# A change to a kernel

A Trainium2 kernel in raw Bass. Each change is traced through the code before it is run; then its result is given, and at the end why.

## The inputs

From the reference program:

~~~python
D_MODEL = 2048
BATCH = 1
SEQ = 512
DEPTH = 1
D_MIX = D_MODEL
N_MIXERS = 4
D_GROUP = D_MIX // N_MIXERS
HEAD_DIM = 128
N_HEADS = D_GROUP // HEAD_DIM
CHUNK = 128
CONV_WIDTH = 3
POOL_WINDOWS = (2, 4, 8, 16)
N_POOL = len(POOL_WINDOWS)
D_IN_PROJ = D_GROUP + 2 * D_GROUP + 3 * D_GROUP + D_GROUP
N_EXPERT_GROUPS = 4
EXPERTS_PER_GROUP = 8
N_EXPERTS = N_EXPERT_GROUPS * EXPERTS_PER_GROUP
TOP_K = 2
D_EXPERT = 768
MOE_BLOCK = 128
EPS = 1e-6
kernel_name = "hybrid_fourier_sgu_conv_pool_hmoe_encoder"
_drawn_inputs = setup_inputs
def setup_inputs(seed: int = 0) -> dict:
    key = jax.random.key(seed)
    ks = jax.random.split(key, 20)
    f32 = jnp.float32
    L = DEPTH
    def nrm(k, shape, scale):
        return jax.random.normal(k, shape, f32) * scale
    return {
        "x": nrm(ks[0], (BATCH, SEQ, D_MODEL), 1.0),
        "mix_norm": 1.0 + nrm(ks[1], (L, D_MODEL), 0.02),
        "w_in": nrm(ks[2], (L, D_MODEL, D_IN_PROJ), D_MODEL ** -0.5),
        "w_fourier": nrm(ks[3], (L, D_GROUP, D_GROUP), D_GROUP ** -0.5),
        "w_spatial": nrm(ks[4], (L, N_HEADS, CHUNK, CHUNK), CHUNK ** -0.5),
        "b_spatial": 1.0 + nrm(ks[5], (L, N_HEADS, CHUNK), 0.1),
        "conv_w": nrm(ks[6], (L, CONV_WIDTH, D_GROUP), CONV_WIDTH ** -0.5),
        "w_pool": nrm(ks[7], (L, N_POOL, HEAD_DIM, HEAD_DIM), HEAD_DIM ** -0.5),
        "pool_scale": 1.0 + nrm(ks[8], (L, D_GROUP), 0.1),
        "out_norm": 1.0 + nrm(ks[9], (L, N_MIXERS, D_GROUP), 0.02),
        "w_out": nrm(ks[10], (L, D_MIX, D_MODEL), D_MIX ** -0.5),
        "ffn_norm": 1.0 + nrm(ks[11], (L, D_MODEL), 0.02),
        "w_group": nrm(ks[12], (L, D_MODEL, N_EXPERT_GROUPS), D_MODEL ** -0.5),
        "b_group": nrm(ks[13], (L, N_EXPERT_GROUPS), 0.01),
        "w_router": nrm(ks[14], (L, D_MODEL, N_EXPERTS), D_MODEL ** -0.5),
        "b_router": nrm(ks[15], (L, N_EXPERTS), 0.01),
        "w_gate": nrm(ks[16], (L, N_EXPERTS, D_MODEL, D_EXPERT), D_MODEL ** -0.5),
        "w_up": nrm(ks[17], (L, N_EXPERTS, D_MODEL, D_EXPERT), D_MODEL ** -0.5),
        "w_down": nrm(ks[18], (L, N_EXPERTS, D_EXPERT, D_MODEL), D_EXPERT ** -0.5),
        "final_norm": 1.0 + nrm(ks[19], (D_MODEL,), 0.02),
    }
def setup_inputs(seed=0):
    import zlib
    import numpy as np
    out = dict(_drawn_inputs(seed))
    spreads = {}
    factors = {'ffn_norm': 2.684, 'b_group': 5.406, 'b_router': 6.74, 'final_norm': 2.912}
    for name, (base, spread) in spreads.items():
        noise = np.random.default_rng([zlib.crc32(name.encode()), seed]).standard_normal(out[name].shape)
        drawn = base * np.exp(spread * noise) if base else spread * noise
        out[name] = __import__('jax').numpy.asarray(drawn.astype(out[name].dtype))
    for name, factor in factors.items():
        out[name] = (out[name] * factor).astype(out[name].dtype)
    return out
~~~

## The kernel

This version passes the check below. Parts that the changes do not touch are left out, as marked.

~~~python
from contextlib import ExitStack
import concourse.bass as bass
import numpy as np
from concourse import mybir
F32 = mybir.dt.float32
F32R = mybir.dt.float32r
I32 = mybir.dt.int32
U32 = mybir.dt.uint32
ALU = mybir.AluOpType
ACT = mybir.ActivationFunctionType
AX = mybir.AxisListType
P = 128
T = 512
D = 2048
DG = 512
HD = 128
NH = DG // HD
NT = T // P
KT = D // P
# ... lines 20 to 23 left out
PAD = 8
POOLW = T + 2 * PAD
G = 4
# ... lines 27 to 38 left out
UK = 4
NU = KT // UK
CHUNKS = (0, 2, 1, 6, 4, 5, 3)
GROUPS = (0, 1, 3, 2)
FOURIER, SPATIAL, POOLING, CONV = range(4)
IN_UNITS = NCH * NU
UNITS = IN_UNITS + NT * NU
RAW = 3
# ... lines 47 to 54 left out
HALF = D // 2
LAST = ((0, 0, 3), (0, 3, 6), (1, 0, 3), (1, 3, 5), (1, 5, 6))
SUMS = ((0, 0), (0, 1), (0, 2), (0, 3), (1, 0), (1, 1), (1, 2), (1, 3))
ADDS = ((0, 0), (0, 1), (0, 2), (0, 3), (1, 0), (1, 1), (1, 2), (1, 3))
TAIL = tuple((E - 2 + b, part) for b in (0, 1) for part in range(4)) + tuple((E - 2 + b, part) for b in (0, 1) for part in (4, 5))
def added(c, t):
    return ADDS.index((c, t)) + 1
def nth_tile(n):
# ... lines 63 to 71 stand in the diff
            return ctx.enter_context(nc.semaphore(name))
        KB = 256
        R = 32 * KB
        with ExitStack() as first:
            _, split_h, split_w0, split_w1 = [first.enter_context(nc.sbuf_tensor(f"split_{name}", [P, R], F32R))
# ... lines 77 to 79 left out
        ps = ctx.enter_context(nc.psum_tensor("banks", [P, 8, 512], F32))
        x2_dram = nc.dram_tensor("x2_rows", (T, D), F32).ap()
        def at(off, *dims):
            n = int(np.prod(dims))
            r = min(off // R, 4)
            off -= r * R
            v = regions[r][:, off:off + n]
            if len(dims) == 2:
                v = v.rearrange("p (a b) -> p a b", a=dims[0])
            if len(dims) == 3:
                v = v.rearrange("p (a b c) -> p a b c", a=dims[0], b=dims[1])
            if len(dims) == 4:
                v = v.rearrange("p (a b c d) -> p a b c d", a=dims[0], b=dims[1], c=dims[2])
            return v
# ... lines 94 to 99 stand in the diff
        raw = [at(RAWS + s * 8 * KB, UK, DG) for s in range(RAW)]
# ... lines 101 to 121 stand in the diff
        conv_a = at(ZE, T + 2)
        conv_t = at(ZE + 514, T)
        rc = at(ZF, NH, T)
        o = SM
        ident = at(o, P); o += P
        mean_w = at(o, P); o += P
        ones = at(o, P); o += P
        before = at(o, P); o += P
        rstd_x = at(o, T)
# ... lines 131 to 133 left out
        cols = at(o, NCOL); o += NCOL
        bias36 = at(o, G + E); o += G + E
        lg = at(o, NT, G + E); o += NT * (G + E)
        gain_pk = at(o, KT); o += KT
        edges = at(o, NH, 2, PAD); o += NH * 2 * PAD
        row_slot = [at(o, P), at(CD, P)]; o += P
        stat = at(o, 24); o += 24
        part = at(o, NT, 4); o += 4 * NT
# ... lines 142 to 210 left out
        win_v = w_in[0].rearrange("(k p) n -> p k n", p=P)
        wout_v = w_out[0].rearrange("(k p) n -> p k n", p=P)
        x2_v = x2_dram.rearrange("(t p) n -> p t n", p=P)
        wg_v = w_gate[0].rearrange("e (p k) n -> e p k n", k=KT)
# ... lines 215 to 226 stand in the diff
        final_landed = sem("final_landed")
        tile_landed = [sem(f"tile_landed{s}") for s in range(RING + 1)]
        last_landed = [sem(f"last_landed{k}") for k in range(len(LAST))]
        last_down, last_hi, last_lo = sem("last_down"), sem("last_hi"), sem("last_lo")
        last_sum, last_added, f_redone, f_pre = sem("last_sum"), sem("last_added"), sem("f_redone"), sem("f_pre")
# ... lines 232 to 253 stand in the diff
        x2_sq, x2_rms = sem("x2_sq"), sem("x2_rms")
        x2_saved = [sem("x2_saved0"), sem("x2_saved1")]
# ... lines 256 to 277 left out
        def _(sp):
            def raw_unit(u):
                c, q = divmod(u, NU)
                if u < IN_UNITS:
                    src = win_v[:, q * UK:(q + 1) * UK, CHUNKS[c] * DG:(CHUNKS[c] + 1) * DG]
                else:
                    n, g = c - NCH, GROUPS[q]
                    src = wout_v[:, g * UK:(g + 1) * UK, n * DG:(n + 1) * DG]
# ... lines 286 to 310 stand in the diff
                t = GROUPS[nth]
                sp.wait_ge(y_hi_split, NH * (nth + 1))
                sp.wait_ge(y_lo_split, NH * (nth + 1))
                sp.dma_start(x_sb[:, t, :], x_v[:, t, :]).then_inc(x_back[t], 16)
# ... lines 315 to 317 left out
            sp.dma_start(wr[:, :, 0:G], w_group[0].rearrange("(k p) n -> p k n", p=P)).then_inc(router_landed, 16)
            sp.dma_start(wr[:, :, G:], w_router[0].rearrange("(k p) n -> p k n", p=P)).then_inc(router_landed, 16)
            sp.dma_start(bias36[:, 0:G], b_group.to_broadcast([P, G])).then_inc(router_landed, 16)
            sp.dma_start(bias36[:, G:], b_router.to_broadcast([P, E])).then_inc(router_landed, 16)
# ... lines 322 to 330 left out
            def weight(expert, part, slot, landed):
                if part < 4:
                    src = (wg_v, wu_v)[part // 2]
                    q = part % 2
                    sp.dma_start(ring_gu[slot], src[expert, :, q * QK:(q + 1) * QK, :]).then_inc(landed, 16)
                else:
                    sp.dma_start(ring_down[slot], wdn_v[expert, part - 4]).then_inc(landed, 16)
# ... lines 338 to 340 left out
            def save_columns(n):
                sp.wait_ge(x2_stored, NT * n + NT)
                sp.dma_start(x2_v[:, :, n * 512:(n + 1) * 512], x_sb[:, :, n * 512:(n + 1) * 512]).then_inc(x2_saved[0], 16)
# ... lines 344 to 408 left out
        def _(pool):
# ... lines 410 to 466 left out
            g.iota(tokens, [[1, T]], -NOBODY, 0, allow_small_or_imprecise_dtypes=True).then_inc(tokens_ready, 1)
# ... lines 468 to 476 left out
            pool.wait_ge(w_used, UNITS)
# ... lines 478 to 492 left out
            for t in range(NT):
                pool.wait_ge(last_added, added(0, t))
                g.tensor_tensor(gained[:, t, :], x_sb[:, t, 0:FINAL], final_row[:, 0:FINAL], ALU.mult).then_inc(f_gained, 1)
# ... lines 496 to 547 stand in the diff
                    a.activation(sq[nth][:, m, :], yT[:, group * NH + m, :], ACT.Square).then_inc(sq_ready, 1)
            def rms(nth, bank):
                ae.wait_ge(ms_ps, nth + 1)
                if nth > 1:
                    ae.wait_ge(y_normed, NH * (nth - 1))
                a.activation(rstd[nth % 2], ps[:, bank, :], ACT.Sqrt, bias=eps).then_inc(rms_ready, 1)
            def split_high(nth):
                ae.wait_ge(w_used, IN_UNITS - NU + nth + 1)
                for m in range(NH):
# ... lines 557 to 563 stand in the diff
                a.activation(yT[:, m, :], ps[:, m, :], ACT.Copy).then_inc(yf_stored, 1)
            squares(FOURIER, 0, yf_stored, 0)
            squares(SPATIAL, 1, mix_stored, 0)
            rms(FOURIER, 4)
            rms(SPATIAL, 5)
            for m in range(NH):
                ae.wait_ge(pool_ps, m + 1)
                a.activation(yT[:, 12 + m, :], ps[:, m, :], ACT.Copy, scale=cols[:, C_SCALE + m:C_SCALE + m + 1])\
                    .then_inc(pool_stored, 1)
            squares(POOLING, 3, pool_stored, 0)
            rms(POOLING, 4)
# ... lines 575 to 581 stand in the diff
                j = NT * n + t
# ... lines 583 to 585 left out
                a.activation(junk2[j % 2], x_sb[:, t, n * 512:(n + 1) * 512], ACT.Square,
                             accum_out=part[:, t, n:n + 1]).then_inc(x2_sq, 1)
# ... lines 588 to 602 left out
            a.activation(stat[:, 16:20], stat[:, 12:16], ACT.Sqrt, bias=eps, scale=1.0 / D).then_inc(x2_rms, 1)
            ae.wait_ge(x2_rms, 3)
            ae.wait_ge(exp_in, 1)
            for t in range(NT):
                a.activation(lgm[:, t, :], lgm[:, t, :], ACT.Exp, scale=stat[:, 20 + t:21 + t]).then_inc(exp_out, 1)
            ae.wait_ge(exp_in, 2)
            for t in range(NT):
                a.activation(v4[:, 5, t:t + 1], v4[:, 5, t:t + 1], ACT.Exp, scale=stat[:, 20 + t:21 + t]).then_inc(exp_out, 1)
# ... lines 611 to 664 left out
            def rms_last(t):
                ae.wait_ge(last_added, max(added(0, t), added(1, t)))
                if t < NT - 1:
                    src, junk_t, pre = x_sb[:, t, HALF:], junk3[3 + t], stat[:, 16 + t:17 + t]
                else:
                    src, junk_t, pre = x_sb[:, t, :], junk4, eps
                a.activation(junk_t, src, ACT.Square, accum_out=stat[:, t:t + 1]).then_inc(f_sq, 1)
                ae.wait_ge(f_sq, t + 1)
                a.activation(stat[:, NT + t:NT + t + 1], stat[:, t:t + 1], ACT.Sqrt, bias=pre, scale=1.0 / D).then_inc(f_rms, 1)
            def scale_rest(t):
                ae.wait_ge(f_gained, t + 1)
                ae.wait_ge(f_rinv, t + 1)
                a.activation(x_sb[:, t, 0:FINAL], gained[:, t, :], ACT.Copy, scale=stat[:, 8 + t:9 + t]).then_inc(out_rest_ready, 1)
# ... lines 678 to 686 left out
            scale_rest(3)
# ... lines 688 to 706 stand in the diff
                return mm
            def w_in_unit(u):
                if u > 1:
                    pe.wait_ge(w_ready, u + 1)
                if u % NU < NU - 1:
# ... lines 712 to 725 stand in the diff
                            mm.then_inc(z_ps, 1)
                mm.then_inc(w_used, 1)
            def w_in_pass(kk, w, h):
                for m in range(4):
# ... lines 730 to 738 stand in the diff
                w_in_pass(kk, w_hi, h_hi)
                pe.wait_ge(ht_lo, kk + 1)
# ... lines 741 to 763 stand in the diff
                    pe.wait_ge(ab_stored, s - 1)
                for h in range(NH):
                    c = (h % 2) * 2 * HD
                    mm = t_.matmul(ps[:, 2 * (s % 2) + h // 2, c:c + 2 * HD], z_parity[:, h, s // 2, :, s % 2], dfth,
                                   start=True, stop=True)
                mm.then_inc(ab_ps, 1)
            def seq_dft(h, bank):
                for r in (0, 1):
                    half = ps[:, bank, r * (T // 2):(r + 1) * (T // 2)]
                    for c in (0, 1):
                        for a in (0, 1):
                            s = 2 * a + r
# ... lines 776 to 786 stand in the diff
                                   start=(k == 0), stop=(k == NH - 1))
# ... lines 788 to 808 stand in the diff
            head_dft(0)
            head_dft(1)
            w_in_unit(5)
            head_dft(2)
            head_dft(3)
            w_in_unit(6)
# ... lines 815 to 817 left out
            seq_dft(1, 1)
# ... lines 819 to 844 stand in the diff
            w_in_unit(13)
# ... lines 846 to 851 stand in the diff
            pe.wait_ge(mix_biased, NH)
# ... lines 853 to 866 stand in the diff
            for u in (21, 22, 23):
# ... lines 868 to 874 stand in the diff
            def out_step(u, kk, t):
                n, q = divmod(u - IN_UNITS, NU)
                k, s, rows_t = q * UK + kk, u % 2, slice(t * P, (t + 1) * P)
                for y, w in ((y_hi, w_hi), (y_hi, w_lo), (y_lo, w_hi)):
                    mm = t_.matmul(ps[:, 4 * ((n + 1) % 2) + t, :], y[:, k, rows_t], w[s][:, kk, :],
                                   start=(k == 0 and y is y_hi and w is w_hi), stop=(k == KT - 1 and y is y_lo))
                return mm
            def out_unit(u):
                n, q = divmod(u - IN_UNITS, NU)
                pe.wait_ge(w_ready, u + 1)
                if q < NU - 1:
                    for kk in range(UK):
                        if n == 0:
                            pe.wait_ge(y_lo_split, UK * q + kk + 1)
                        for t in range(NT):
                            mm = out_step(u, kk, t)
                else:
                    if n == 0:
                        pe.wait_ge(y_lo_split, KT)
                    for t in range(NT):
                        for kk in range(UK):
                            mm = out_step(u, kk, t)
                        mm.then_inc(*((xo_ps, 1) if t < NT - 1 else (w_used, 1)))
# ... lines 898 to 902 left out
                mm.then_inc(w_used, 1)
# ... lines 904 to 1020 left out
            def down_last(pieces):
                for piece in pieces:
                    c, first, last = LAST[piece]
# ... lines 1024 to 1073 left out
            def landed(n):
# ... lines 1075 to 1111 left out
            with pe.If(n_over > 0):
# ... lines 1113 to 1116 left out
                with pe.Fori(PAIRS, PAIRS + OVER_PAIRS) as i:
                    pe.wait_ge(comb_added, i * 8)
                    plan(i)
                    for b in (0, 1):
                        transpose_rows(i, b)
                        pe.wait_ge(hte_ready, i * 4 + (2 * b + 2))
                        for part in range(PARTS):
# ... lines 1124 to 1127 left out
                            pe.wait_ge(over_landed[part], i * 32 + (16 * (b + 1) - 32 * PAIRS))
# ... lines 1129 to 1138 left out
        def _(ve):
            v = nc.vector
            done = 0
            def then(ins):
                nonlocal done
# ... lines 1144 to 1155 stand in the diff
                if u >= 2:
                    ve.wait_ge(w_used, u - 1)
                v.tensor_copy(w_hi[u % 2], raw[u % RAW]).then_inc(w_hi_ready, 1)
            def chunk_done(c, m):
                if m < 3:
                    ve.wait_ge(z_ps, 3 * c + m + 1)
                else:
                    ve.wait_ge(w_used, NU * (c + 1))
            def store_z(c):
                for m in range(NH):
# ... lines 1166 to 1172 stand in the diff
            split_high(1)
            low_h(5)
            low_h(6)
            low_h(7)
            split_high(2)
# ... lines 1178 to 1193 stand in the diff
            split_high(5)
            def store_ab(s):
                ve.wait_ge(ab_ps, s + 1)
                bank = 2 * (s % 2)
                v.tensor_copy(ab[:, s].rearrange("p (a b) c -> p a (b c)", a=2), ps[:, bank:bank + 2, :])\
                    .then_inc(ab_stored, 1)
            def store_ft(h):
                ve.wait_ge(ft_ps, h + 1)
                bank = (0, 1, 4, 5)[h]
                v.tensor_copy(fT[:, h, T // 2:], ps[:, bank, T // 2:]).then_inc(ft_odd, 1)
                ve.wait_ge(ft_odd, h + 1)
                v.tensor_tensor(fT[:, h, 0:T // 2], ps[:, bank, 0:T // 2], fT[:, h, T // 2:], ALU.add).then_inc(ft_even, 1)
# ... lines 1206 to 1212 left out
            store_ab(2)
            store_ab(3)
# ... lines 1215 to 1234 stand in the diff
                v.tensor_tensor(yT[:, 4 + h, :].rearrange("p (n q) -> p n q", n=NT), by_chunk,
                                bsp[:, h:h + 1, :].to_broadcast([P, NT, P]), ALU.add).then_inc(mix_biased, 1)
            for h in range(NH):
                ve.wait_ge(mix_biased, h + 1)
                ve.wait_ge(u_gelu, h + 1)
                v.tensor_tensor(yT[:, 4 + h, :], yT[:, 4 + h, :], z_u[:, h, :], ALU.mult).then_inc(mix_stored, 1)
            store_z(3)
# ... lines 1242 to 1248 stand in the diff
                    v.memset(pool_in[:, 0:PAD], 0.0)
                    v.memset(pool_in[:, PAD + T:], 0.0)
                then(v.tensor_copy(pool_in[:, PAD:PAD + T], z))
                src, width = pool_in, 1
                while width < w:
# ... lines 1254 to 1256 left out
                    src, width = dst, 2 * width
# ... lines 1258 to 1263 left out
                v.scalar_tensor_tensor(z, src[:, o:o + T], 1.0 / w, z, ALU.mult, ALU.subtract).then_inc(pooled, 1)
# ... lines 1265 to 1277 left out
            def convolve(m):
# ... lines 1279 to 1283 left out
                v.tensor_tensor(rc[:, m, :], conv_t, rstd_x, ALU.mult).then_inc(conv_ready, 1)
# ... lines 1285 to 1295 left out
            normalize(SPATIAL)
            split_high(23)
# ... lines 1298 to 1304 stand in the diff
            convolve(0)
            convolve(1)
# ... lines 1307 to 1315 left out
            for m in range(NH):
# ... lines 1317 to 1322 stand in the diff
            split_low(CONV)
            split_high(31)
            split_high(32)
            def add_x(n, t):
                if t < NT - 1:
                    ve.wait_ge(xo_ps, 3 * n + t + 1)
                else:
                    ve.wait_ge(w_used, IN_UNITS + NU * (n + 1))
                tile = x_sb[:, t, n * 512:(n + 1) * 512]
                v.tensor_tensor(tile, ps[:, 4 * ((n + 1) % 2) + t, :], tile, ALU.add).then_inc(x2_stored, 1)
            def add_logits(n):
                ve.wait_ge(logits_ps, NT * (n + 1))
                if n == NT - 1:
                    got = ps[:, xt_bank(n):xt_bank(n) + NT, 0:G + E]
                    v.tensor_tensor(lg, got, lg, ALU.add).then_inc(logits_added, 1)
                elif n == 0:
                    v.tensor_copy(lgT, ps[:, xt_bank(n), :]).then_inc(logits_added, 1)
                else:
                    ve.wait_ge(logits_added, n)
                    v.tensor_tensor(lgT, ps[:, xt_bank(n), :], lgT, ALU.add).then_inc(logits_added, 1)
            for n in range(NT):
# ... lines 1344 to 1351 left out
                if n == 0:
                    ve.wait_ge(router_landed, 64)
                    v.tensor_tensor(wr, wr, cols[:, C_FFN:C_FFN + KT].rearrange("p (a b) -> p a b", b=1)
                                    .to_broadcast([P, KT, G + E]), ALU.mult).then_inc(wr_scaled, 1)
# ... lines 1356 to 1368 left out
            turned = ps[:, 5, 0:NT * (G + E)].rearrange("p (a b) -> p a b", a=NT)
# ... lines 1370 to 1543 left out
            def add_last(c, t):
# ... lines 1545 to 1547 left out
                bank = 2 + 2 * (nth % 3)
                v.tensor_tensor(tile, ps[:, bank:bank + 2, :], tile, ALU.add).then_inc(last_added, 1)
# ... lines 1550 to 1573 left out
            for t in range(NT):
                rinv = stat[:, 8 + t:9 + t]
                ve.wait_ge(f_rms, t + 1)
                v.reciprocal(rinv, stat[:, NT + t:NT + t + 1]).then_inc(f_rinv, 1)
# ... lines 1578 to 1585 stand in the diff
    seq = 2 * np.pi * (np.multiply.outer(rows, n[:T // 2]) % T) / T
    m = np.arange(HD)
    head = 2 * np.pi * (np.outer(m, m) % HD) / HD
    scale = 1.0 / np.sqrt(T * HD)
    edge = np.ones((NH, 2, PAD))
    for g, w in enumerate(WINDOWS):
        for j in range(w // 2):
            edge[g, 0, j] = w / (j + w // 2)
            edge[g, 1, j] = w / (w - 1 - j)
    return {
        "dft_seq": np.stack([np.cos(seq), np.sin(seq)]).astype(np.float32),
        "dft_head": np.concatenate([np.cos(head) * scale, -np.sin(head) * scale], axis=1).astype(np.float32),
        "edge_scale": np.tile(edge.reshape(1, -1), (P, 1)).astype(np.float32),
    }
def kernel(**inputs):
    import concourse.bacc as bacc
    from concourse.bass_utils import run_bass_kernel_spmd
# ... lines 1603 to 1609 stand in the diff
    build(nc, *args)
    r = run_bass_kernel_spmd(nc, [arrays], core_ids=[0])
    return r.results[0]["out_0"]
~~~

## The check

Each version is built for the chip and then run in the instruction-level simulator with its race detector on. The run must end, and the outputs must be finite and agree with the reference within bounds. A version can fail by a data race, a semaphore race, a deadlock, NaN or inf, wrong values, a read of memory that it has not written, or a refusal by the build. The simulator fills memory that was never written with NaN and refuses most reads of bytes that still belong to an earlier tile.

## Change 1, to the kernel above

~~~diff
--- before.py
+++ after.py
@@ -63,9 +63,13 @@
     return divmod(n, PARTS) if n < TILES - 2 * PARTS else TAIL[n - (TILES - 2 * PARTS)]
 C_MIX, C_OUT, C_FFN, C_SCALE, C_CONV = 0, KT, 2 * KT, 3 * KT, 3 * KT + NH
 NCOL = C_CONV + 3 * NH
-def build(nc, x, mix_norm, w_in, w_fourier, w_spatial, b_spatial, conv_w, w_pool, pool_scale, out_norm,
-          w_out, ffn_norm, w_group, b_group, w_router, b_router, w_gate, w_up, w_down, final_norm,
-          dft_seq, dft_head, edge_scale, out):
+X_PIECES = ((0, 1), (1, 2), (2, 4), (4, 8), (8, 12), (12, 16))
+def x_piece(k):
+    return [first <= k < last for first, last in X_PIECES].index(True)
+def stored(chunk):
+    return NH * max(chunk - 1, min(chunk, 1))
+def build(nc, x, w_in, w_fourier, b_spatial, w_pool, w_out, ffn_norm, w_group, b_group, w_router, b_router,
+          w_gate, w_up, w_down, final_norm, x_turned, columns, spatial_turned, dft_seq, dft_head, edge_scale, out):
     ctx = ExitStack()
     with ctx:
         def sem(name):
@@ -94,6 +98,8 @@
         X, H, W0, W1, Z, RAWS, CD, SM = (k * KB for k in (0, 32, 64, 96, 128, 176, 200, 201))
         ZA, ZB, ZC, ZD, ZE, ZF = (Z + k * 8 * KB for k in range(6))
         x_sb = at(X, NT, D)
+        xT = at(X, KT, T)
+        x_early = [at(o, D) for o in (ZB, ZC, ZD, ZB)]
         h_hi, h_lo = (h[:, 0:KT * T].rearrange("p (a b) -> p a b", a=KT) for h in (split_h, split_w1))
         y_hi, y_lo = h_hi, h_lo
         yT = at(X, KT, T)
@@ -101,21 +107,18 @@
         w_hi, w_lo = ([split_w0[:, o:o + UK * DG].rearrange("p (a b) -> p a b", a=UK) for o in (c, c + 16 * KB)]
                       for c in (0, 8 * KB))
         zT = [at(o, NH, T) for o in (ZC, ZF, ZC, ZD, ZF, ZA)]
-        z_four, z_v, z_u, z_pool, z_gate, z_val = zT
-        rows, rows_mix = at(ZF + 512, P), at(ZF + 640, P)[0:KT]
-        junk = at(ZD, D)
+        z_four, _, z_u, z_pool, z_gate, z_val = zT
         dft = at(ZA, 2, NT, T // 2)
         dfth = at(CD, 2 * HD)
         ab = at(X + 16 * KB, NT, NH, 2 * HD)
         fT = at(ZD, NH, T)
         wf = at(ZE, NH, DG)
-        vq = at(ZA, NH, NT, HD)
-        ws_raw = at(ZB, NH, P)
+        v_rows = at(ZF, NT, DG)
         wsT = at(ZB + 512, NH, P)
         bsp = at(ZB + 1024, NH, P)
         wp = at(ZB + 1536, NH, HD)
         rstd = [at(ZB, T), at(ZB + 512, T)]
-        sq = [at(o, NH, T) for o in (ZF, ZA, ZC, ZA)]
+        sq = [at(o, NH, T) for o in (ZA, ZF, ZC, ZA)]
         pool_in = at(ZE, POOLW)
         pool_a = at(ZE + POOLW, POOLW)
         pool_b = at(ZE + 2 * POOLW, POOLW)
@@ -215,12 +218,13 @@
         wu_v = w_up[0].rearrange("e (p k) n -> e p k n", k=KT)
         wdn_v = w_down[0].rearrange("e (q p k) n -> e q p k n", q=2, p=P)
         x_v = x[0].rearrange("(t p) n -> p t n", p=P)
+        xT_v = x_turned.rearrange("(k p) t -> p k t", p=P)
         out_v = out[0].rearrange("(t p) n -> p t n", p=P)
-        x_landed = [sem(f"x_landed{j}") for j in range(5)]
-        raw0_landed, mix_landed = sem("raw0_landed"), sem("mix_landed")
+        xT_landed = [sem(f"xT_landed{j}") for j in range(len(X_PIECES))]
+        raw0_landed, cols_landed = [sem(f"raw0_landed{j}") for j in range(2)], sem("cols_landed")
+        early_landed = [sem(f"early_landed{t}") for t in range(NT)]
         x_back = [sem(f"x_back{t}") for t in range(NT)]
-        rows_landed, head_landed, edges_landed, gain_landed = (sem("rows_landed"), sem("head_landed"),
-                                                               sem("edges_landed"), sem("gain_landed"))
+        head_landed, edges_landed, gain_landed = sem("head_landed"), sem("edges_landed"), sem("gain_landed")
         dft_landed, wf_landed, mixw_landed = sem("dft_landed"), sem("wf_landed"), sem("mixw_landed")
         router_landed = sem("router_landed")
         raw_landed = [sem(f"raw_landed{r}") for r in range(RAW)]
@@ -232,22 +236,19 @@
         over_landed = [sem(f"over_landed{s}") for s in range(PARTS)]
         tile_used = sem("tile_used")
         consts = sem("consts")
-        cols_ps, cols_ready = sem("cols_ps"), sem("cols_ready")
         x_sq, x_rms, x_rinv = sem("x_sq"), sem("x_rms"), sem("x_rinv")
         rstd_ps, rstd_ready = sem("rstd_ps"), sem("rstd_ready")
-        ht_ps, ht_hi, ht_lo = sem("ht_ps"), sem("ht_hi"), sem("ht_lo")
+        ht_hi, ht_lo = sem("ht_hi"), sem("ht_lo")
         w_hi_ready, w0_lo, w_ready, w_used = sem("w_hi_ready"), sem("w0_lo"), sem("w_ready"), sem("w_used")
         z_ps, z_stored = sem("z_ps"), sem("z_stored")
         v_gelu, u_gelu = sem("v_gelu"), sem("u_gelu")
         ab_ps, ab_stored = sem("ab_ps"), sem("ab_stored")
-        vq_ps, vq_stored = sem("vq_ps"), sem("vq_stored")
-        ws_ps, ws_stored = sem("ws_ps"), sem("ws_stored")
         ft_ps, ft_odd, ft_even, ft_stored = sem("ft_ps"), sem("ft_odd"), sem("ft_even"), sem("ft_stored")
         mix_ps, mix_biased, mix_stored = sem("mix_ps"), sem("mix_biased"), sem("mix_stored")
         pooled, pool_ps, pool_stored = sem("pooled"), sem("pool_ps"), sem("pool_stored")
         conv_ready = sem("conv_ready")
         yf_ps, yf_stored = sem("yf_ps"), sem("yf_stored")
-        sq_summed = sem("sq_summed")
+        sq_summed, conv_summed = sem("sq_summed"), sem("conv_summed")
         sq_ready, ms_ps, rms_ready, y_normed = sem("sq_ready"), sem("ms_ps"), sem("rms_ready"), sem("y_normed")
         y_hi_split, y_lo_split = sem("y_hi_split"), sem("y_lo_split")
         xo_ps, x2_stored = sem("xo_ps"), sem("x2_stored")
@@ -286,25 +287,37 @@
                 if u >= RAW:
                     sp.wait_ge(w_ready, u - RAW + 1)
                 sp.dma_start(raw[u % RAW], src).then_inc(raw_landed[u % RAW], 16)
-            def x_columns(j, first, last):
-                sp.dma_start(x_sb[:, :, first:last], x_v[:, :, first:last]).then_inc(x_landed[j], 16)
-            def raw0_half(half, landed):
-                sp.dma_start(raw[0][:, half, :], win_v[:, half, 0:DG]).then_inc(landed, 16)
-            x_columns(0, 0, 256)
-            raw0_half(slice(0, 2), raw0_landed)
-            x_columns(1, 256, 512)
-            raw0_half(slice(2, 4), raw_landed[0])
-            x_columns(2, 512, 1024)
+            def x_piece_in(j):
+                first, last = X_PIECES[j]
+                sp.dma_start(xT[:, first:last, :], xT_v[:, first:last, :]).then_inc(xT_landed[j], 16)
+            def raw0_piece(part, landed):
+                sp.dma_start(raw[0][:, part, :], win_v[:, part, 0:DG]).then_inc(landed, 16)
+            def x_early_in(t):
+                sp.dma_start(x_early[t], x_v[:, t, :]).then_inc(early_landed[t], 16)
+            x_piece_in(0)
+            raw0_piece(slice(0, 1), raw0_landed[0])
+            x_piece_in(1)
+            raw0_piece(slice(1, 2), raw0_landed[1])
+            x_piece_in(2)
+            raw0_piece(slice(2, 4), raw_landed[0])
+            x_piece_in(3)
             raw_unit(1)
-            x_columns(3, 1024, 1536)
-            x_columns(4, 1536, 2048)
+            x_piece_in(4)
             raw_unit(2)
+            x_piece_in(5)
+            x_early_in(0)
+            x_early_in(1)
+            raw_unit(3)
+            x_early_in(2)
+            sp.wait_ge(x_sq, 1)
+            x_early_in(3)
+            raw_unit(4)
             sp.dma_start(dft, dft_seq.rearrange("c t p n -> p c t n")).then_inc(dft_landed, 16)
             sp.dma_start(wf, w_fourier[0].rearrange("(k p) n -> p k n", p=P)).then_inc(wf_landed, 16)
-            for u in range(3, 13):
+            for u in range(5, 13):
                 raw_unit(u)
             sp.wait_ge(ft_ps, NH)
-            sp.dma_start(ws_raw, w_spatial[0].rearrange("h p q -> p h q")).then_inc(mixw_landed, 16)
+            sp.dma_start(wsT, spatial_turned).then_inc(mixw_landed, 16)
             sp.dma_start(bsp, b_spatial.to_broadcast([P, NH, P])).then_inc(mixw_landed, 16)
             sp.dma_start(wp, w_pool[0].rearrange("g c d -> c g d")).then_inc(mixw_landed, 16)
             def x_rows(nth):
@@ -496,52 +509,33 @@
         @block.scalar
         def _(ae):
             a = nc.scalar
-            def rows_in(first, src):
-                ae.dma_start(rows[first - KT:first - KT + src.shape[0]], src).then_inc(rows_landed, 16)
-            ae.dma_start(rows_mix, mix_norm[0].rearrange("(r c) -> r c", c=P)).then_inc(mix_landed, 16)
+            ae.dma_start(cols, columns).then_inc(cols_landed, 16)
+            ae.dma_start(dfth, dft_head).then_inc(head_landed, 16)
+            ae.dma_start(edges.rearrange("p a b c -> p (a b c)"), edge_scale).then_inc(edges_landed, 16)
+            ae.dma_start(gain_pk, ffn_norm[0].rearrange("(p k) -> p k", k=KT)).then_inc(gain_landed, 16)
             ae.wait_ge(consts, 3)
             a.activation(stat[:, 23:24], eps, ACT.Copy)
-            ae.wait_ge(cols_ready, 1)
+            ae.wait_ge(cols_landed, 16)
             def high_h(k):
-                ae.wait_ge(ht_ps, k + 1)
-                a.activation(h_hi[:, k, :], ps[:, 4 + k % 4, :], ACT.Copy, scale=cols[:, C_MIX + k:C_MIX + k + 1])\
+                ae.wait_ge(xT_landed[x_piece(k)], 16)
+                a.activation(h_hi[:, k, :], xT[:, k, :], ACT.Copy, scale=cols[:, C_MIX + k:C_MIX + k + 1])\
                     .then_inc(ht_hi, 1)
             def square_x(t):
-                for j in range(5):
-                    ae.wait_ge(x_landed[j], 16)
-                if t:
-                    ae.wait_ge(x_sq, t)
-                a.activation(junk, x_sb[:, t, :], ACT.Square, accum_out=stat[:, t:t + 1]).then_inc(x_sq, 1)
-            high_h(0)
-            high_h(1)
-            rows_in(C_OUT, out_norm[0].rearrange("m (r c) -> (m r) c", c=P))
-            rows_in(C_FFN, ffn_norm[0].rearrange("(r c) -> r c", c=P))
-            high_h(2)
-            high_h(3)
-            rows_in(C_SCALE, pool_scale[0].rearrange("(r c) -> r c", c=P))
-            rows_in(C_CONV, conv_w[0].rearrange("w (r c) -> (w r) c", c=P))
-            high_h(4)
-            ae.dma_start(dfth, dft_head).then_inc(head_landed, 16)
-            high_h(5)
-            ae.dma_start(edges.rearrange("p a b c -> p (a b c)"), edge_scale).then_inc(edges_landed, 16)
-            high_h(6)
-            ae.dma_start(gain_pk, ffn_norm[0].rearrange("(p k) -> p k", k=KT)).then_inc(gain_landed, 16)
-            high_h(7)
-            high_h(8)
-            for k in range(9, 13):
-                square_x(k - 9)
+                ae.wait_ge(early_landed[t], 16)
+                a.activation(x_early[t], x_early[t], ACT.Square, accum_out=stat[:, t:t + 1]).then_inc(x_sq, 1)
+            for k in range(KT):
                 high_h(k)
+            for t in range(NT):
+                square_x(t)
             ae.wait_ge(x_sq, NT)
             a.activation(stat[:, 4:8], stat[:, 0:4], ACT.Sqrt, bias=eps, scale=1.0 / D).then_inc(x_rms, 1)
-            for k in range(13, 16):
-                high_h(k)
-            for h in range(NH):
-                ae.wait_ge(z_stored, NH + h + 1)
-                a.activation(z_v[:, h, :], z_v[:, h, :], ACT.Gelu).then_inc(v_gelu, 1)
-            for h in range(NH):
-                ae.wait_ge(vq_ps, h + 1)
-                a.activation(vq[:, h].rearrange("p n c -> p (n c)"), ps[:, (6, 7, 4, 5)[h], :], ACT.Copy)\
-                    .then_inc(vq_stored, 1)
+            ae.wait_ge(x_rinv, 1)
+            for t in range(NT):
+                if t < NT - 1:
+                    ae.wait_ge(z_ps, 3 + t + 1)
+                else:
+                    ae.wait_ge(w_used, 2 * NU)
+                a.activation(v_rows[:, t, :], ps[:, 4 + t, :], ACT.Gelu, scale=stat[:, 8 + t:9 + t]).then_inc(v_gelu, 1)
             def squares(nth, group, done, count):
                 for m in range(NH):
                     ae.wait_ge(done, count + m + 1)
@@ -557,7 +551,7 @@
                     ae.wait_ge(y_normed, NH * nth + m + 1)
                     a.activation(y_hi[:, NH * nth + m, :], yT[:, NH * GROUPS[nth] + m, :], ACT.Copy).then_inc(y_hi_split, 1)
             for h in range(NH):
-                ae.wait_ge(z_stored, 2 * NH + h + 1)
+                ae.wait_ge(z_stored, stored(2) + h + 1)
                 a.activation(z_u[:, h, :], z_u[:, h, :], ACT.Gelu).then_inc(u_gelu, 1)
             for m in range(NH):
                 ae.wait_ge(yf_ps, m + 1)
@@ -575,7 +569,7 @@
             split_high(FOURIER)
             split_high(SPATIAL)
             split_high(POOLING)
-            squares(CONV, 2, z_stored, 6 * NH)
+            squares(CONV, 2, z_stored, stored(6))
             rms(CONV, 0)
             split_high(CONV)
             def square_x2(n, t):
@@ -688,19 +682,14 @@
         @block.tensor
         def _(pe):
             t_ = nc.tensor
-            pe.wait_ge(consts, 2)
-            pe.wait_ge(mix_landed, 16)
-            t_.transpose(ps[:, 3, 0:KT], rows_mix, ident[0:KT, 0:KT]).then_inc(cols_ps, 1)
-            def transpose_x(k):
-                pe.wait_ge(x_landed[k // 4 + 1 if k >= 2 else 0], 16)
-                if k >= 4:
-                    pe.wait_ge(ht_lo, k - 3)
-                for t in range(NT):
-                    mm = t_.transpose(ps[:, 4 + k % 4, t * P:(t + 1) * P], x_sb[:, t, k * P:(k + 1) * P], ident)
-                mm.then_inc(ht_ps, 1)
             def w_in_step(u, kk, m):
                 c, q = divmod(u, NU)
                 k, s, cols_m = q * UK + kk, u % 2, slice(m * P, (m + 1) * P)
+                if c == 1:
+                    for h, w in ((h_hi, w_hi), (h_hi, w_lo), (h_lo, w_hi)):
+                        mm = t_.matmul(ps[:, 4 + m, :], h[:, k, cols_m], w[s][:, kk, :],
+                                       start=(k == 0 and w is w_hi and h is h_hi), stop=(k == KT - 1 and h is h_lo))
+                    return mm
                 for w, h in ((w_hi, h_hi), (w_hi, h_lo), (w_lo, h_hi)):
                     mm = t_.matmul(ps[:, 4 * (c % 2) + m, :], w[s][:, kk, cols_m], h[:, k, :],
                                    start=(k == 0 and w is w_hi and h is h_hi), stop=(k == KT - 1 and w is w_lo))
@@ -712,14 +701,16 @@
                     for kk in range(UK):
                         if u == 1:
                             pe.wait_ge(w0_lo, UK + kk + 1)
+                        if u < 3:
+                            pe.wait_ge(ht_lo, 4 * u + kk + 1)
                         for m in range(4):
                             mm = w_in_step(u, kk, m)
-                        if 1 <= u < 3:
-                            transpose_x(4 * u + 4 + kk)
-                            if kk < UK - 1:
-                                pe.wait_ge(ht_lo, 4 * u + kk + 2)
                 else:
+                    if u == 3:
+                        pe.wait_ge(ht_lo, KT)
                     for m in range(4):
+                        if u == 3 and m == 3:
+                            rstd_rows()
                         for kk in range(UK):
                             mm = w_in_step(u, kk, m)
                         if m < 3:
@@ -730,9 +721,13 @@
                     mm = t_.matmul(ps[:, m, :], w[0][:, kk, m * P:(m + 1) * P], h[:, kk, :],
                                    start=(kk == 0 and w is w_hi and h is h_hi), stop=False)
                 return mm
-            transpose_x(0)
-            transpose_x(1)
-            pe.wait_ge(cols_ready, 1)
+            def rstd_rows():
+                pe.wait_ge(x_rinv, 1)
+                pe.wait_ge(consts, 2)
+                for t in range(NT):
+                    mm = t_.matmul(ps[:, 7, t * P:(t + 1) * P], stat[:, 8 + t:9 + t].to_broadcast([P, P]), ident,
+                                   start=True, stop=True)
+                mm.then_inc(rstd_ps, 1)
             for kk in range(UK):
                 pe.wait_ge(w_hi_ready, kk + 1)
                 pe.wait_ge(ht_hi, kk + 1)
@@ -741,23 +736,9 @@
                 w_in_pass(kk, w_hi, h_lo)
                 pe.wait_ge(w0_lo, kk + 1)
                 mm = w_in_pass(kk, w_lo, h_hi)
-                if kk == UK - 1:
-                    mm.then_inc(w_used, 1)
-                for k in ((2, 3), (4,), (5, 6), (7,))[kk]:
-                    transpose_x(k)
-            for u in (1, 2):
-                pe.wait_ge(ht_lo, 4 * u + 1)
+            mm.then_inc(w_used, 1)
+            for u in (1, 2, 3):
                 w_in_unit(u)
-            pe.wait_ge(x_rinv, 1)
-            pe.wait_ge(ht_lo, KT - 2)
-            for t in range(NT):
-                mm = t_.matmul(ps[:, 4, t * P:(t + 1) * P], stat[:, 8 + t:9 + t].to_broadcast([P, P]), ident,
-                               start=True, stop=True)
-            mm.then_inc(rstd_ps, 1)
-            pe.wait_ge(rows_landed, 64)
-            t_.transpose(ps[:, 5, 0:NCOL - KT], rows[0:NCOL - KT], ident[0:NCOL - KT, 0:NCOL - KT]).then_inc(cols_ps, 1)
-            pe.wait_ge(ht_lo, KT)
-            w_in_unit(3)
             z_parity = z_four.rearrange("p h (a i r) -> p h a i r", a=2, r=2)
             def head_dft(s):
                 if s >= 2:
@@ -776,11 +757,6 @@
                             mm = t_.matmul(half, ab[:, s, h, c * HD:(c + 1) * HD], dft[:, c, s, :],
                                            start=(c == 0 and a == 0), stop=(c == 1 and a == 1))
                 mm.then_inc(ft_ps, 1)
-            def transpose_v(h, bank):
-                pe.wait_ge(v_gelu, h + 1)
-                for n in range(NT):
-                    mm = t_.transpose(ps[:, bank, n * P:(n + 1) * P], z_v[:, h, n * P:(n + 1) * P], ident)
-                mm.then_inc(vq_ps, 1)
             def fourier_out(m):
                 for k in range(NH):
                     mm = t_.matmul(ps[:, m, :], wf[:, k, m * P:(m + 1) * P], fT[:, k, :],
@@ -788,21 +764,16 @@
                 mm.then_inc(yf_ps, 1)
             def mix(h):
                 pe.wait_ge(yf_stored, h + 1)
-                pe.wait_ge(vq_stored, h + 1)
                 for n in range(NT):
-                    mm = t_.matmul(ps[:, h, n * P:(n + 1) * P], vq[:, h, n, :], wsT[:, h, :], start=True, stop=True)
+                    mm = t_.matmul(ps[:, h, n * P:(n + 1) * P], v_rows[:, n, h * HD:(h + 1) * HD], wsT[:, h, :],
+                                   start=True, stop=True)
                 mm.then_inc(mix_ps, 1)
             def mean_square(nth, bank):
                 if nth < CONV:
                     pe.wait_ge(sq_summed, 3 * nth + 3)
-                    t_.matmul(ps[:, bank, :], mean_w, sq[nth][:, 0, :], start=True, stop=True).then_inc(ms_ps, 1)
-                    return
-                for m in range(NH):
-                    pe.wait_ge(sq_ready, NH * nth + m + 1)
-                    mm = t_.matmul(ps[:, bank, :], mean_w, sq[nth][:, m, :], start=(m == 0), stop=(m == NH - 1))
-                mm.then_inc(ms_ps, 1)
-            pe.wait_ge(rstd_ready, 1)
-            pe.wait_ge(cols_ready, 2)
+                else:
+                    pe.wait_ge(conv_summed, 3)
+                t_.matmul(ps[:, bank, :], mean_w, sq[nth][:, 0, :], start=True, stop=True).then_inc(ms_ps, 1)
             w_in_unit(4)
             pe.wait_ge(z_stored, NH)
             pe.wait_ge(head_landed, 16)
@@ -819,26 +790,15 @@
             w_in_unit(7)
             pe.wait_ge(ft_stored, 2)
             w_in_unit(8)
-            pe.wait_ge(z_stored, 2 * NH)
+            pe.wait_ge(v_gelu, NT)
             seq_dft(2, 4)
             seq_dft(3, 5)
             w_in_unit(9)
-            transpose_v(0, 6)
-            transpose_v(1, 7)
             w_in_unit(10)
+            w_in_unit(11)
             pe.wait_ge(ft_stored, NH)
-            transpose_v(2, 4)
-            transpose_v(3, 5)
-            pe.wait_ge(vq_stored, 1)
-            pe.wait_ge(mixw_landed, 48)
-            for h in range(NH):
-                mm = t_.transpose(ps[:, 6, h * P:(h + 1) * P], ws_raw[:, h, :], ident)
-            mm.then_inc(ws_ps, 1)
-            w_in_unit(11)
-            pe.wait_ge(vq_stored, NH)
-            pe.wait_ge(ws_stored, 1)
             w_in_unit(12)
-            pe.wait_ge(z_stored, 3 * NH)
+            pe.wait_ge(z_stored, stored(3))
             pe.wait_ge(wf_landed, 16)
             fourier_out(0)
             fourier_out(1)
@@ -846,6 +806,7 @@
             fourier_out(2)
             fourier_out(3)
             w_in_unit(14)
+            pe.wait_ge(mixw_landed, 48)
             for h in range(NH):
                 mix(h)
             w_in_unit(15)
@@ -853,14 +814,14 @@
             w_in_unit(16)
             w_in_unit(17)
             pe.wait_ge(consts, 5)
-            pe.wait_ge(z_stored, 4 * NH)
+            pe.wait_ge(z_stored, stored(4))
             w_in_unit(18)
             mean_square(FOURIER, 4)
             mean_square(SPATIAL, 5)
             w_in_unit(19)
             pe.wait_ge(rms_ready, 2)
             w_in_unit(20)
-            pe.wait_ge(z_stored, 5 * NH)
+            pe.wait_ge(z_stored, stored(5))
             for m in range(NH):
                 pe.wait_ge(pooled, m + 1)
                 t_.matmul(ps[:, m, :], wp[:, m, :], z_pool[:, m, :], start=True, stop=True).then_inc(pool_ps, 1)
@@ -868,7 +829,7 @@
                 w_in_unit(u)
             pe.wait_ge(pool_stored, NH)
             w_in_unit(24)
-            pe.wait_ge(z_stored, 6 * NH)
+            pe.wait_ge(z_stored, stored(6))
             mean_square(POOLING, 4)
             for u in (25, 26, 27):
                 w_in_unit(u)
@@ -1144,12 +1105,11 @@
                 done += 1
                 ins.then_inc(dve_done, 1)
                 ve.wait_ge(dve_done, done)
-            ve.wait_ge(cols_ps, 1)
-            v.tensor_copy(cols[:, 0:KT], ps[:, 3, 0:KT]).then_inc(cols_ready, 1)
-            ve.wait_ge(cols_ready, 1)
+            ve.wait_ge(cols_landed, 16)
             def low_h(k):
+                ve.wait_ge(xT_landed[x_piece(k)], 16)
                 ve.wait_ge(ht_hi, k + 1)
-                v.scalar_tensor_tensor(h_lo[:, k, :], ps[:, 4 + k % 4, :], cols[:, C_MIX + k:C_MIX + k + 1],
+                v.scalar_tensor_tensor(h_lo[:, k, :], xT[:, k, :], cols[:, C_MIX + k:C_MIX + k + 1],
                                        h_hi[:, k, :].bitcast(F32), ALU.mult, ALU.subtract).then_inc(ht_lo, 1)
             def split_high(u):
                 ve.wait_ge(raw_landed[u % RAW], 16 * (u // RAW + 1))
@@ -1166,7 +1126,7 @@
                     chunk_done(c, m)
                     v.tensor_tensor(zT[c][:, m, :], ps[:, 4 * (c % 2) + m, :], rstd_x, ALU.mult).then_inc(z_stored, 1)
             for kk in range(UK):
-                ve.wait_ge(raw_landed[0] if kk >= 2 else raw0_landed, 16)
+                ve.wait_ge(raw_landed[0] if kk >= 2 else raw0_landed[kk], 16)
                 v.tensor_copy(w_hi[0][:, kk, :], raw[0][:, kk, :]).then_inc(w_hi_ready, 1)
                 low_h(kk)
             low_h(4)
@@ -1178,16 +1138,12 @@
             for k in range(8, 12):
                 low_h(k)
             split_high(3)
-            low_h(12)
-            low_h(13)
+            for k in range(12, 16):
+                low_h(k)
             ve.wait_ge(x_rms, 1)
             v.reciprocal(stat[:, 8:12], stat[:, 4:8]).then_inc(x_rinv, 1)
-            low_h(14)
-            low_h(15)
             ve.wait_ge(rstd_ps, 1)
-            v.tensor_copy(rstd_x, ps[:, 4, :]).then_inc(rstd_ready, 1)
-            ve.wait_ge(cols_ps, 2)
-            v.tensor_copy(cols[:, KT:], ps[:, 5, 0:NCOL - KT]).then_inc(cols_ready, 1)
+            v.tensor_copy(rstd_x, ps[:, 7, :]).then_inc(rstd_ready, 1)
             split_high(4)
             ve.wait_ge(rstd_ready, 1)
             store_z(0)
@@ -1215,20 +1171,18 @@
             split_high(8)
             store_ft(0)
             store_ft(1)
-            store_z(1)
             split_high(9)
             store_ft(2)
             store_ft(3)
             split_high(10)
             split_high(11)
             split_high(12)
-            ve.wait_ge(ws_ps, 1)
-            v.tensor_copy(wsT.rearrange("p a b -> p (a b)"), ps[:, 6, :]).then_inc(ws_stored, 1)
             store_z(2)
             split_high(13)
             split_high(14)
             split_high(15)
             split_high(16)
+            ve.wait_ge(mixw_landed, 48)
             for h in range(NH):
                 ve.wait_ge(mix_ps, h + 1)
                 by_chunk = ps[:, h, :].rearrange("p (n q) -> p n q", n=NT)
@@ -1242,7 +1196,7 @@
             split_high(17)
             ve.wait_ge(yf_ps, NH)
             ve.wait_ge(edges_landed, 16)
-            ve.wait_ge(z_stored, 4 * NH)
+            ve.wait_ge(z_stored, stored(4))
             def pool_windows(g, w):
                 z = z_pool[:, g, :]
                 if g == 0:
@@ -1298,7 +1252,7 @@
             split_high(24)
             store_z(5)
             split_high(25)
-            ve.wait_ge(z_stored, 6 * NH)
+            ve.wait_ge(z_stored, stored(6))
             ve.wait_ge(pooled, NH)
             v.memset(conv_a[:, 0:1], 0.0)
             then(v.memset(conv_a[:, T + 1:T + 2], 0.0))
@@ -1317,6 +1271,10 @@
                 chunk_done(6, m)
                 v.tensor_tensor(yT[:, 8 + m, :], ps[:, m, :], rc[:, m, :], ALU.mult).then_inc(z_stored, 1)
             split_high(29)
+            for m in (1, 2, 3):
+                ve.wait_ge(sq_ready, NH * CONV + m + 1)
+                v.tensor_tensor(sq[CONV][:, 0, :], sq[CONV][:, 0, :], sq[CONV][:, m, :], ALU.add).then_inc(conv_summed, 1)
+                ve.wait_ge(conv_summed, m)
             split_low(POOLING)
             split_high(30)
             normalize(CONV)
@@ -1578,8 +1536,16 @@
                 ve.wait_ge(f_rinv, t + 1)
                 v.scalar_tensor_tensor(x_sb[:, t, FINAL:], x_sb[:, t, FINAL:], rinv, final_row[:, FINAL:],
                                        ALU.mult, ALU.mult).then_inc(out_ready, 1)
-_INS = ["x", "mix_norm", "w_in", "w_fourier", "w_spatial", "b_spatial", "conv_w", "w_pool", "pool_scale", "out_norm",
-        "w_out", "ffn_norm", "w_group", "b_group", "w_router", "b_router", "w_gate", "w_up", "w_down", "final_norm"]
+_INS = ["x", "w_in", "w_fourier", "b_spatial", "w_pool", "w_out", "ffn_norm", "w_group", "b_group", "w_router", "b_router",
+        "w_gate", "w_up", "w_down", "final_norm"]
+def turned(inputs):
+    by_channel = [np.asarray(inputs[name], np.float32).reshape(-1, P) for name in
+                  ("mix_norm", "out_norm", "ffn_norm", "pool_scale", "conv_w")]
+    return {
+        "x_turned": np.ascontiguousarray(inputs["x"][0].T),
+        "columns": np.ascontiguousarray(np.concatenate(by_channel).T),
+        "spatial_turned": np.ascontiguousarray(np.transpose(inputs["w_spatial"][0], (2, 0, 1))),
+    }
 def tables():
     n = np.arange(T)
     rows = n.reshape(2, P, 2).transpose(0, 2, 1).reshape(NT, P)
@@ -1603,7 +1569,7 @@
     nc = bacc.Bacc("TRN2", target_bir_lowering=False, num_devices=1)
     arrays, args = {}, []
     given = {name: np.ascontiguousarray(inputs[name]) for name in _INS}
-    for name, a in {**given, **tables()}.items():
+    for name, a in {**given, **turned(inputs), **tables()}.items():
         arrays[f"in_{name}"] = a
         args.append(nc.dram_tensor(f"in_{name}", a.shape, mybir.dt.from_np(a.dtype), kind="ExternalInput").ap())
     args.append(nc.dram_tensor("out_0", (1, T, D), F32, kind="ExternalOutput").ap())
~~~

### Trace

1. Hunks in order.
- H1: `X_PIECES`, `x_piece`, `stored`, new `build` signature.
- H2: `xT` on X, `x_early` on ZB, ZC, ZD, ZB.
- H3: `z_v` and `rows` go; `v_rows` at ZF; `sq` becomes (ZA, ZF, ZC, ZA).
- H4 and H5: semaphores `xT_landed`, `raw0_landed[2]`, `cols_landed`, `early_landed`, `conv_summed` come; `ht_ps`, `cols_*`, `vq_*`, `ws_*`, `rows_landed` go.
- H6: SP loads x turned, then rows for the norms; `wsT` comes directly by DMA.
- H7 and H8: ScalarE makes `h_hi` from `xT`, squares in place, and writes Gelu to `v_rows` from banks 4 to 7.
- PE: chunk 1 swaps its operands; `rstd_rows` uses bank 7; transposes go; several waits change.
- DVE: `low_h` reads `xT`; `store_z(1)` goes; conv squares are summed.
- Host: `turned`, `_INS`.

2. Arguments. `given`, then `turned` (x_turned, columns, spatial_turned), then `tables`, then out. The signature lists fifteen inputs ending in `final_norm`, then the same names in that order. They match.

3. `columns`: 16 + 16 + 16 + 4 + 12 = 64 rows of 128, transposed to [128, 64]. Offsets C_OUT=16, C_FFN=32, C_SCALE=48, C_CONV=52 and NCOL=64 agree. `spatial_turned` is (q, h, p), which is what transposing `ws_raw[:, h, :]` gave.

4. `h` production. `high_h(k)` waits for `xT_landed[x_piece(k)]`; k=0 gives piece 0, k=5 gives piece 3, k=15 gives piece 5. `low_h` waits for the same piece and for `ht_hi` k+1. Both DVE inputs start at partition 0. The PE waits: unit 1 wants `ht_lo` 5 to 8, unit 2 wants 9 to 12, unit 3 wants 16. DVE issues low_h(8..11) before `split_high(3)`, and that one wants `w_used` 2, which units 0 and 1 give. No cycle.

5. Can SP stall everything at `sp.wait_ge(x_sq, 1)`? All six xT pieces, early 0 to 2 and raw units 0 to 3 are issued before it. raw_unit(3) wants `w_ready` 1, from unit 0 only. ScalarE runs sixteen `high_h`, then square_x(0) on early 0, so x_sq reaches 1. Early 3 then lands and x_sq reaches 4. PE stops in unit 3 at m=3 for `x_rinv`, which needs low_h(15) and x_rms; neither needs PE past `w_used` 2. It ends.

6. Early tiles. early 3 reuses ZB: its DMA waits for x_sq 1, after the in-place Square on early 0, and the second Square waits for `early_landed[3]`. Each accumulator takes its own stat column. z_four (ZC) is written after `rstd_ready`, fT (ZD) later still, and `wsT` goes into ZB after `ft_ps` 4. All follow x_sq 4 through x_rms and x_rinv.

7. Bank 7. `rstd_rows` fills it during unit 3, whose own group is in bank 3, so no first-matmul flag clears another group's bits. DVE reads it with `v.tensor_copy(rstd_x, ps[:, 7, :])`. Unit 4 overwrites bank 7 at m=3, and `pe.wait_ge(rstd_ready, 1)` is removed. What holds unit 4? `pe.wait_ge(w_ready, u + 1)` is 5. The low half of unit 4 must subtract its high half, produced by `split_high(4)`, which stands after the copy on DVE. The Trainium skill's VectorE page says the next op starts only when the pipe is empty, and its PSUM page calls the queue strict FIFO. The copy's read is therefore over. The line where the low half waits for `w_hi_ready` is left out.

8. Chunk 1 values. Stationary is `h[:, k, cols_m]`, moving is `w[s][:, kk, :]`: out is [token, 512 channels] in bank 4+m, one full bank. Start is at k=0 with (h_hi, w_hi), first of three; stop is at k=15 with h_lo, last. ScalarE applies the token's `stat[:, 8 + t]` before Gelu. Waits: z_ps 4, 5, 6, then w_used 8. Unit 7 gives exactly those. `mix` takes `v_rows[:, n, h*HD:...]` as [q, c], the layout `vq` had.

9. Banks 4 to 7 after unit 7. seq_dft(2, 4) and (3, 5) follow `v_gelu` 4, so all four reads are over. Unit 12 writes 4 to 7 after `ft_stored` NH, which covers 4 and 5; 6 and 7 were freed by v_gelu. Banks 0 to 3: `fourier_out` follows stored(3).

10. Counts. stored(2)=4, stored(3)=8, stored(4)=12, stored(5)=16, stored(6)=20. With chunk 1 not stored, the chunks done before are {0}, {0,2}, up to {0,2,3,4,5}: 4, 8, 12, 16, 20. All agree. z_ps still rises three times in chunk 1, so `3 * c + m + 1` holds.

11. Does Square into ZF destroy `v_rows` early? `sq[1][:, 0, :]` covers `v_rows[:, 0, :]`, which mix(1) to mix(3) still read. ScalarE waits only for `mix_stored` 1. DVE, however, runs its first loop over all four `mix_ps` before the second loop raises `mix_stored`, so 1 there implies mix_ps 4. The order holds. z_gate later overwrites ZF after z_ps 13, raised in unit 19, after `mean_square(SPATIAL, 5)` in program order.

12. ZA: sq[FOURIER] follows yf_stored, hence all seq_dft reads of `dft`. z_val comes in chunk 5, after mean_square(FOURIER). `vq` is gone from there.

13. Weights for the mix: PE waits for `mixw_landed` 48 before `mix`, and DVE before `bsp`. SP issues these three after ft_ps 4, which PE reaches after unit 8 without needing raw 13. DVE's order `split_high(9)`, store_ft(2), store_ft(3), `split_high(10)` matches PE: seq_dft(2), seq_dft(3) stand before unit 9, unit 10 wants the later split. split_high(12) wants w_used 11, given by unit 10.

14. Conv sum. DVE waits for sq_ready 14, 15, 16; each add is followed by a wait for `conv_summed` m. ScalarE reaches squares(CONV) after split_high(POOLING), which wants w_used 27 and the pooling normalisation. The latter has to precede `split_low(POOLING)`, and so stands before the new loop; its line is left out. Chunk 6's stores are before it. PE waits for `conv_summed` 3; the sum needs w_used 28 at most, so a call after unit 27 cannot block.

15. Raw slot 0: kk 0 and 1 wait for raw0_landed[kk], kk 2 and 3 for `raw_landed[0]` at 16, still one increment for unit 0. Semaphore total: plus 8, minus 9, so no growth. The GpSimd section is mostly left out; whether it names a removed semaphore cannot be read here.

16. Weighing. No printed line gives a fault. The riskiest new access is unit 4 on bank 7 without its own wait, closed by `w_ready` 5 behind `split_high(4)`; next is sq[SPATIAL] over `v_rows`, closed by DVE's two separate loops. The forecast is a pass, with some doubt left for the unseen GpSimd lines.

Verdict before the run: it passes the check (chance of passing: 85 in 100).

### Result

The version passed the check. It also gave the right result on a Trainium2 chip.

## Why change 1 passed

A near version deadlocked:

~~~text
DeadlockException: Deadlock detected!
simulate(): machine quiescent with 21 timeline(s) still parked — deadlock:
  core 0 I-105: parked on SemWait { wait: SyncWait { sync_type: semaphore, id: 163, ant_name: Some("w_ready"), wait_mode: sem_ge_imm, wait_value: Some(16), wait_reg: None }, receive_overhead_ns: 0 }
  core 0 I-1074: parked on SemWait { wait: SyncWait { sync_type: semaphore, id: 166, ant_name: Some("z_stored"), wait_mode: sem_ge_imm, wait_value: Some(9), wait_reg: None }, receive_overhead_ns: 8 }
[cut]
~~~

From that version to this one:

~~~diff
--- before.py
+++ after.py
@@ -68,5 +68,5 @@
     return [first <= k < last for first, last in X_PIECES].index(True)
 def stored(chunk):
-    return NH * chunk if chunk else NH
+    return NH * max(chunk - 1, min(chunk, 1))
 def build(nc, x, w_in, w_fourier, b_spatial, w_pool, w_out, ffn_norm, w_group, b_group, w_router, b_router,
           w_gate, w_up, w_down, final_norm, x_turned, columns, spatial_turned, dft_seq, dft_head, edge_scale, out):
~~~

The easiest place to break was the `z_stored` count. Chunk 1 no longer goes through `store_z`: ScalarE writes `v_rows` from the banks, and `store_z(1)` is gone. Each chunk that is stored raises `z_stored` by four, so before chunks 2 to 6 it stands at 4, 8, 12, 16 and 20. `return NH * max(chunk - 1, min(chunk, 1))` gives exactly these.

The near version's `NH * chunk` gives 8, 12, 16, 20 and 24. Its first Gelu of chunk 2 then waits for `stored(2) + h + 1` = 9, the value in the message (`z_stored`, 9), where 5 is right. After `store_z(2)` the count is only 8. PE stands before `fourier_out(0)` at `stored(3)` = 12, so `w_used` stays at 13. DVE's `split_high(15)` wants 14, so `store_z(3)`, the only source of a ninth increment, is never reached. That closes the cycle. The wait for `w_ready` 16 is likely SP's for raw unit 18, a consequence.

The deciding rule comes from the code: a semaphore threshold must not exceed the increments that can precede it. The message confirms it.

The trace in hindsight. The forecast was right. Step 10 decided it: 4, 8, 12, 16, 20 recounts correctly.

Step 15 is false: "plus 8, minus 9". The diff adds 14 semaphores (6, 2, 1, 4, 1) and removes 15; the net of minus one stands.

Step 7 is false in "the next op starts only when the pipe is empty": the VectorE page adds that an op that is not held starts earlier. Its closure for bank 7 also rests on the left-out low half of the split.

Step 14 rested on left-out lines for `normalize(POOLING)` and the conv `mean_square`, and step 15 left the GpSimd names open. The pass settles these for the simulator, and one right chip result does not prove the bank 7 order.

To carry over. When one chunk's store leaves a shared counting semaphore, recount every later threshold as the increments that can really come before it, the per-tile `+ h + 1` waits included, and check that the producer of the next increment does not stand behind the waiter.
